# A change to a kernel

A Trainium2 kernel in raw Bass. Each change is traced through the code before it is run; then its result is given, and at the end why.

## The inputs

From the reference program:

~~~python
D_MODEL = 1024
BATCH = 1
SEQ = 128
DEPTH = 2
DEC_BATCH = 1
DEC_SEQ = 256
PAST_LEN = 128
GRID_W = 64
BLOCK = 128
ROPE_BASE = 10000.0
EPS = 1e-6
NEG_INF = -1e30
N_MOD = 6
POOL_WINDOWS = (2, 4, 8, 16)
POOL_GROUPS = 4
POOL_GROUP_DIM = 128
POOL_WIDTH = POOL_GROUPS * POOL_GROUP_DIM
SWA_HEADS = 8
SWA_KV_HEADS = 2
SWA_GROUP = SWA_HEADS // SWA_KV_HEADS
SWA_HEAD_DIM = 64
SWA_WINDOW = 128
MLA_HEADS = 8
MLA_Q_RANK = 384
MLA_KV_RANK = 256
MLA_NOPE_DIM = 64
MLA_ROPE_DIM = 32
MLA_QK_DIM = MLA_NOPE_DIM + MLA_ROPE_DIM
MLA_V_DIM = 64
N_BRANCHES = 3
BRANCH_A_WIDTH = POOL_WIDTH
BRANCH_B_WIDTH = SWA_HEADS * SWA_HEAD_DIM
BRANCH_C_WIDTH = MLA_HEADS * MLA_V_DIM
IN_WIDTHS = (POOL_WIDTH, SWA_HEADS * SWA_HEAD_DIM, SWA_KV_HEADS * SWA_HEAD_DIM,
             SWA_KV_HEADS * SWA_HEAD_DIM, MLA_Q_RANK, MLA_KV_RANK, MLA_ROPE_DIM,
             N_BRANCHES * D_MODEL)
IN_WIDTH = sum(IN_WIDTHS)
N_EXPERTS = 16
EXPERT_HIDDEN = 1024
CAPACITY_FACTOR = 2
~~~

The reference program's inputs, by name, type and shape:

~~~text
x_prompt: float32 [1, 128, 1024]
x_sample: float32 [1, 256, 1024]
cache_swa_k: float32 [1, 2, 128, 2, 64]
cache_swa_v: float32 [1, 2, 128, 2, 64]
cache_mla_ckv: float32 [1, 2, 128, 256]
cache_mla_krope: float32 [1, 2, 128, 32]
c: float32 [1, 1024]
c_ctx: float32 [1024]
w_mod: float32 [2, 1024, 6144]
b_mod: float32 [2, 6144]
norm1_g: float32 [2, 1024]
norm2_g: float32 [2, 1024]
w_in: float32 [2, 1024, 5024]
pool_w: float32 [2, 4, 128, 128]
pool_scale: float32 [2, 512]
swa_q_g: float32 [2, 64]
swa_k_g: float32 [2, 64]
sink: float32 [2, 8]
mla_q_norm_g: float32 [2, 384]
w_q_b: float32 [2, 384, 768]
mla_kv_norm_g: float32 [2, 256]
w_kv_b: float32 [2, 256, 1024]
mla_q_g: float32 [2, 96]
mla_k_g: float32 [2, 96]
w_br_a: float32 [2, 512, 1024]
w_br_b: float32 [2, 512, 1024]
w_br_c: float32 [2, 512, 1024]
w_out: float32 [2, 1024, 1024]
w_router: float32 [2, 1024, 16]
w_gate: float32 [2, 16, 1024, 1024]
w_up: float32 [2, 16, 1024, 1024]
w_down: float32 [2, 16, 1024, 1024]
~~~

## The kernel

This version passes the check below. Parts that the changes do not touch are left out, as marked.

~~~python
from contextlib import ExitStack
import numpy as np
import concourse.bass as bass
from concourse import mybir
F32 = mybir.dt.float32
ALU = mybir.AluOpType
ACT = mybir.ActivationFunctionType
AX = mybir.AxisListType.X
P = 128
D = 1024
KB = D // P
L = 2
T = 3
TOK = T * P
EPS = 1e-6
SH, SD = 8, 64
MH, MQ, NOPE, ROPE, MV = 8, 96, 64, 32, 64
# ... lines 18 to 22 left out
NP = NE // 2
NM = (SH + MH) // 2
UNIT = 2048
RING = 8
RINGX = 16
EARLY = (8, 10, 12)
DOUBLES = EARLY + (0, 2, 4, 6) + (14,)
# ... lines 30 to 36 stand in the diff
          ("slotno", 2 * SLOTS), ("band", 2 * P), ("ropes", 2 * 2 * SD), ("ropem", 2 * 2 * ROPE)]
CONST = {}
_at = 0
# ... lines 40 to 83 left out
            out[g, t0:t0 + n] = 1.0 / (np.clip(t + w // 2, 0, n) - np.clip(t - w // 2, 0, n))
    return out.reshape(1, 4 * TOK)
FRONT, BACK = tuple(range(KB // 2)), tuple(range(KB // 2, KB))
# ... lines 87 to 100 stand in the diff
            use(("seg", s, t), 3 * s + t)
    for k, i in enumerate((1, 3)):
        use(("mod", i), 6 + k)
# ... lines 104 to 108 left out
    use(("mod", 6), 1)
# ... lines 110 to 115 left out
    use(("mod", 7), 7)
# ... lines 117 to 121 left out
    for i in (8, 9):
        use(("mod", i), (7, 0)[i % 2])
# ... lines 124 to 144 left out
    for i in (4, 5):
        use(("mod", i), i - 1)
# ... lines 147 to 153 left out
    for name, b in ((("wo", 0, 1), 5), (("wo", 1, 1), 6), (("wo", 0, 2), 7), (("xt", 1, 0), 0), (("xt", 1, 1), 1),
                    (("wo", 1, 2), 5), (("rpart", 1), 2), (("wo", 0, 0), 6), (("xt", 2, 0), 0), (("xt", 2, 1), 1),
                    (("route", 1), 3), (("rpart", 2), 2), (("wo", 1, 0), 7), (("route", 2), 3), (("xt", 0, 0), 5),
                    (("afft", 0), 4), (("mod", 10), 6), (("xt", 0, 1), 5), (("mod", 11), 7), (("rpart", 0), 4),
                    (("route", 0), 6), (("slt", 0), 5), (("afft", 1), 6), (("slt", 1), 7), (("modb", 10, 0), 5),
                    (("modb", 11, 0), 4)):
        use(name, b)
    count, where = [0] * 8, {}
    for name, bank in uses:
# ... lines 163 to 169 stand in the diff
GROUP = [3, 3, 3, 3, 10, 2, 2, 8]
NG = NP // 2
BANKS = [m + NG * k for m, k in zip(MIXED, GROUP)]
def plan_units():
    units = []
    for i in (0, 2):
        units += [("mod", i, 0), ("mod", i, 1)]
    units += [("seg", 0, 0)]
    for i in (1, 3):
        units += [("mod", i, 0), ("mod", i, 1)]
# ... lines 180 to 182 left out
    for i in (6, 7):
        units += [("mod", i, 0), ("mod", i, 1)]
    units += [("wq", 0, 0), ("wq", 1, 0)]
    for i in (8, 9):
        units += [("mod", i, 0), ("mod", i, 1)]
    units += [("wkv", 0, 0)]
    for b in range(3):
        if b == 2:
            for i in (4, 5):
                units += [("mod", i, 0), ("mod", i, 1)]
# ... lines 193 to 223 left out
def hybrid_step(nc, a, outs):
    with ExitStack() as ctx:
        def sb(name, shape):
            return ctx.enter_context(nc.sbuf_tensor(name, shape, F32))
        def sem(name):
            return ctx.enter_context(nc.semaphore(name))
        x = sb("x", [P, T, D])
        hT = sb("hT", [P, KB, TOK])
        xn = sb("xn", [P, T, D])
# ... lines 233 to 249 left out
        rstd = sb("rstd", [P, 98])
# ... lines 251 to 305 left out
        selT = view(17536, TOK)
        hidT = view(17920, KB, P)
        osb = view(18944, D)
# ... lines 309 to 317 left out
        bank = [ctx.enter_context(nc.psum_tensor(f"bank{b}", [P, 512], F32)) for b in range(8)]
# ... lines 319 to 334 left out
        bank_full = [sem(f"bank_full{b}") for b in range(8)]
        bank_read = [sem(f"bank_read{b}") for b in range(8)]
        landed = [sem(f"landed{s}") for s in range(RINGX)]
        first_half_used = sem("first_half_used")
        x_in = sem("x_in")
# ... lines 340 to 342 left out
        out_done = sem("out_done")
# ... lines 344 to 350 left out
        xss_ready = sem("xss_ready")
        var_ready = sem("var_ready")
        rstd_ready = sem("rstd_ready")
        xn_ready = sem("xn_ready")
# ... lines 355 to 380 left out
        gsel_ready = sem("gsel_ready")
        vsel_ready = sem("vsel_ready")
        xcur_ready = sem("xcur_ready")
# ... lines 384 to 390 stand in the diff
            e.wait_ge(bank_full[b], n + 1)
            return bank[b]
        def wait_read(e, l, name):
            b, n = turn(l, name)
            e.wait_ge(bank_read[b], n + 1)
        def read(l, name, ins):
            b, _ = turn(l, name)
            ins.then_inc(bank_read[b], 1)
        def in_pair(l, b, gr, c, k):
            return l * BANKS[b] + MIXED[b] + gr * GROUP[b] + c * PAIR[b] + k
        def for_groups(e, body):
# ... lines 402 to 407 stand in the diff
        def steps(e, s):
            count = [0]
            def step(ins):
# ... lines 411 to 419 left out
        def row_of(i):
            return g2slot[:, (i - 8) * 512:(i - 7) * 512] if i in (8, 9) else modrow[:, MODROW[i], :]
# ... lines 422 to 424 left out
        def _(sp):
            sp.dma_start(cond, a["condT"]).then_inc(const_in, 16)
            sp.dma_start(const[:, :], a["const"]).then_inc(const_in, 16)
            sp.dma_start(cols[:, :, :], a["cols"]).then_inc(const_in, 16)
            sp.dma_start(x[:, 0, :], a["x_prompt"][0]).then_inc(x_in, 16)
            sp.dma_start(x[:, 1:3, :], a["x_sample"][0].rearrange("(t p) d -> p t d", p=P)).then_inc(x_in, 16)
            def wait_pair(l, gr, c, j):
                g, h = j // 2, j % 2
                if h == 0:
                    sp.wait_ge(first_half_used, l * HALVES + len(FIRSTS) + 6 * (2 * gr + c) + g + 1)
                else:
                    b = (0, 1, 2, 3, 5, 6)[g]
                    sp.wait_ge(bank_full[b], in_pair(l, b, gr, c, PROJECT[b]) + 1)
            def wait_mixing(l, u):
                if u in FIRST_AT:
                    sp.wait_ge(first_half_used, l * HALVES + FIRST_AT[u] + 1)
                else:
                    wait_full(sp, l, last_group(u))
# ... lines 443 to 447 left out
            def load_early(l):
                wait_full(sp, l, ("o", NM - 1))
                for j in range(len(EARLY)):
                    load_double(l, 0, j)
            def load_group(l, gr, first):
                for j in range(len(EARLY) if first else 0, 24):
# ... lines 454 to 458 left out
                    elif s >= RING:
                        sp.wait_ge(x_mixed, 3 * (l + 1))
                        sp.wait_ge(xss_ready, 6 * (l + 1))
# ... lines 462 to 466 left out
            for l in range(L):
                for n, u in enumerate(UNITS):
# ... lines 469 to 471 left out
                    elif l > 0:
                        wait_pair(l - 1, NG - 1, 1, 12 - ND + DOUBLES.index(s - s % 2))
                    width = unit_width(u)
                    sp.dma_start(ring[:, s, 0:width], a["w_mix"][l, n, :, 0:width]).then_inc(landed[s], 16)
                    if n == AFTER_ATTENTION:
                        load_early(l)
# ... lines 478 to 487 stand in the diff
            step = steps(pool, pool_step)
            step(nc.gpsimd.memset(mhalf[:, :], -0.5))
            nc.gpsimd.memset(wrout[:, :, :], 0.0).then_inc(pads_zero, 1)
            events = [0]
            def power(c0, n):
                events[0] += 1
                pool.wait_ge(var_ready, events[0])
                nc.gpsimd.tensor_tensor(rstd[:, c0:c0 + n], var[:, c0:c0 + n], mhalf[:, 0:n], ALU.pow)\
                    .then_inc(rstd_ready, 1)
            for l in range(L):
                if l == 0:
                    pool.wait_ge(pads_zero, 1)
                else:
                    x_final(pool, l - 1)
                loads = [
# ... lines 503 to 506 left out
                    (kT[:, TOK:512], a["ctx_kT"][l]),
                    (vtok[:, 3, :], a["ctx_v"][l]),
                    (ckvT[:, :, TOK:512], a["ctx_ckvT"][l].rearrange("(k p) t -> p k t", p=P)),
# ... lines 510 to 516 stand in the diff
                    pool.dma_start(dst, src).then_inc(layer_in, 16)
                for lo, hi in ((0, 8), (136, 152), (408, 416)):
                    step(nc.gpsimd.memset(upad[:, :, lo:hi], 0.0))
                for t in range(T):
                    power(3 + 8 * t, 8)
                for t in range(T):
                    power(27 + 4 * t, 4)
                pool.wait_ge(layer_in, 16 * NLOAD * (l + 1))
                for g in range(4):
                    wait_read(pool, l, ("u", g))
                    src, w = upad[:, g, :], 1
                    for k in range(g + 1):
                        dst = win[:, k % 2, :]
# ... lines 530 to 532 left out
                        step(nc.gpsimd.tensor_tensor(dst[:, lo:hi], src[:, lo - back:hi - back],
                                                     src[:, lo + ahead:hi + ahead], ALU.add))
                        src, w = dst, 2 * w
# ... lines 536 to 541 left out
                for t in range(T):
                    power(39 + 8 * t, 8)
# ... lines 544 to 546 left out
                pool.dma_start(gb, a["b_mod"][l, 2 * D:3 * D].partition_broadcast(P)).then_inc(gate_row_in, 16)
                pool.dma_start(g2slot[:, :], a["b_mod"][l, 5 * D:6 * D].partition_broadcast(P)).then_inc(gate_row_in, 16)
# ... lines 549 to 558 left out
                pool.wait_ge(gsel_ready, 3 * (l * NG + 1))
                values(0, 0)
                pool.wait_ge(bank_full[BANK_Y], in_pair(l, BANK_Y, 0, 0, 0) + 1)
                values(0, 1)
                with pool.Fori(1, NG) as gr:
                    pool.wait_ge(gsel_ready, 3 * (l * NG + gr + 1))
                    pool.wait_ge(bank_full[BANK_Y], in_pair(l, BANK_Y, gr - 1, 1, 0) + 1)
                    values(gr, 0)
                    pool.wait_ge(bank_full[BANK_Y], in_pair(l, BANK_Y, gr, 0, 0) + 1)
                    values(gr, 1)
        @block.scalar
        def _(act):
# ... lines 571 to 573 left out
            F(cs[:, :, :], cond, ACT.Tanh, scale=0.5).then_inc(cond_tanh, 1)
            sq = [0]
            def square(src, c0, n, more):
# ... lines 577 to 579 left out
                dst = sqb[:, b, c0:c0 + n]
                if len(src.shape) == 3:
                    dst = dst.rearrange("p (h d) -> p h d", d=src.shape[2])
                ins = F(dst, src, ACT.Square)
                if more:
                    step(ins)
                else:
                    ins.then_inc(sq_ready, 1)
# ... lines 588 to 593 stand in the diff
                    xs[0] += 1
            xs = [0]
            def mod_row(l, i):
                ps = wait_full(act, l, ("mod", i))
                read(l, ("mod", i), F(row_of(i), ps[:, :], ACT.Copy))
            def h_evac(l, name, kb):
                k = 0
                ps = wait_full(act, l, (name, kb))
                step(F(hT[:, kb, 0:P], ps[:, 0:P], ACT.Identity, scale=amp[k][:, kb, 0:1], bias=shift[k][:, kb, 0:1]))
                read(l, (name, kb), F(hT[:, kb, P:TOK], ps[:, P:TOK], ACT.Identity, scale=amp[k][:, kb, 1:2],
                                      bias=shift[k][:, kb, 1:2]))
            def h_raw(l, kb):
                ps = wait_full(act, l, ("h1", kb))
                ins = F(hT[:, kb, :], ps[:, 0:TOK], ACT.Copy)
                read(l, ("h1", kb), ins)
                wait_read(act, l, ("h1", kb))
            def h_scale(l, kb):
                for k, (lo, hi) in enumerate(((0, P), (P, TOK))):
                    F(hT[:, kb, lo:hi], hT[:, kb, lo:hi], ACT.Identity, scale=amp[0][:, kb, k:k + 1],
                      bias=shift[0][:, kb, k:k + 1]).then_inc(back_ready, 1)
            def exps(l, m, j):
                scale = SD ** -0.5 if m < SH // 2 else MQ ** -0.5
                act.wait_ge(negm_ready, 16 * l + 2 * m + j + 1)
                sa, _ = turn(l, ("sa", m, j))
                sbk, _ = turn(l, ("sb", m, j))
                step(F(prob[:, j, 0:P], bank[sa][:, 0:P], ACT.Exp, bias=negm[:, j, 0:1], scale=scale,
                       accum_out=rsum[:, j, 0:1]))
                read(l, ("sa", m, j), F(prob[:, j, P:512], bank[sa][:, P:512], ACT.Exp, bias=negm[:, j, 1:2], scale=scale,
# ... lines 622 to 625 left out
                read(l, ("sb", m, j), F(prob[:, j, 512:896], bank[sbk][:, 0:TOK], ACT.Exp, bias=negm[:, j, 2:3],
                                        scale=scale, accum_out=rsum[:, j, 2:3]))
            def gate_tanh(l, b, j):
                ps = wait_full(act, l, ("gate", b, j))
                if 8 * b + j >= 2:
# ... lines 631 to 648 stand in the diff
                for kb in BACK[1::2]:
                    h_scale(l, kb)
                for t in range(T):
# ... lines 652 to 658 left out
                for t in range(T):
                    ps = wait_full(act, l, ("seg", 2, t))
                    step(F(qctok[:, t, 256:QR], ps[:, 0:P], ACT.Copy))
                    c0 = 27 + 4 * t
                    act.wait_ge(cseg_read, 3 * l + t + 1)
                    step(F(yaT[:, 0, 0:QR], qctok[:, t, :], ACT.Square, accum_out=ss[:, c0 + 2:c0 + 3]))
                    step(F(yaT[:, 1, 0:KVR], ps[:, P:QR], ACT.Square, accum_out=ss[:, c0 + 3:c0 + 4]))
# ... lines 666 to 669 left out
                for g in range(4):
                    ps = wait_full(act, l, ("u", g))
                    step(F(upad[:, g, 8:8 + P], ps[:, 0:P], ACT.Copy))
                    read(l, ("u", g), F(upad[:, g, 152:408], ps[:, P:TOK], ACT.Copy))
                mod_row(l, 6)
                for dst, src, s in ((outs[2][0, l], ktok[:, 0, :], ktok_ready), (outs[3][0, l], vtok[:, 0, :], None),
                                    (outs[4][0, l], ckvtok[:, 0, :], ckvtok_ready), (outs[5][0, l], kr[:, 0, :], None)):
                    if s is not None:
                        act.wait_ge(s, 3 * l + 1)
                    act.dma_start(dst, src).then_inc(cache_out, 16)
# ... lines 680 to 741 left out
                def square_x(t):
                    act.wait_ge(x_mixed, 3 * l + TURN[t] + 1)
                    act.wait_ge(xss_ready, xs[0])
                    F(junk, x[:, t, :], ACT.Square, accum_out=ss[:, 95 + t:96 + t]).then_inc(xss_ready, 1)
# ... lines 746 to 756 left out
                def normal_x(t):
                    act.wait_ge(rstd_ready, NPOW * (l + 1) - T + TURN[t] + 1)
                    F(xn[:, t, :], x[:, t, :], ACT.Copy, scale=rstd[:, 95 + t:96 + t]).then_inc(xn2_ready, 1)
# ... lines 760 to 778 left out
                def gathered(gr):
                    for b in (0, 2):
                        act.wait_ge(bank_full[b], in_pair(l, b, gr, 0, 0) + 1)
                        for i in range(2):
# ... lines 783 to 786 left out
                            F(xcur[:, kb, :, CP:USED], v[:, :, CP:USED], ACT.Identity, scale=amp[k][:, kb, 1:2],
                              bias=shift[k][:, kb, 1:2]).then_inc(xcur_ready if i == 0 else bank_read[b], 1)
                def group_step(gr, more):
                    for c in range(2):
                        for h in range(2):
                            b = BANK_G[h]
                            act.wait_ge(bank_full[b], in_pair(l, b, gr, c, PROJECT[b]) + 1)
                            F(th[:, h, :], bank[b][:, :], ACT.Tanh, scale=0.5).then_inc(th_ready, 1)
                        for h in range(2):
                            act.wait_ge(bank_full[BANK_T], in_pair(l, BANK_T, gr, c, h) + 1)
                            F(hidT[:, 4 * h:4 * h + 4, :], bank[BANK_T][:, :].rearrange("p (b t) -> p b t", t=P), ACT.Copy)\
                                .then_inc(bank_read[BANK_T], 1)
                        act.wait_ge(bank_full[BANK_Y], in_pair(l, BANK_Y, gr, c, 0) + 1)
                        F(selT, bank[BANK_Y][:, 0:TOK], ACT.Copy).then_inc(bank_read[BANK_Y], 1)
# ... lines 801 to 806 left out
        def _(dve):
# ... lines 808 to 811 left out
            def variance(c0, n, width, last=True):
                ins = V.tensor_scalar(var[:, c0:c0 + n], ss[:, c0:c0 + n], 1.0 / width, EPS, ALU.mult, ALU.add)
                if last:
                    ins.then_inc(var_ready, 1)
                else:
                    step(ins)
            def wait_rstd():
                ev[0] += 1
                dve.wait_ge(rstd_ready, ev[0])
            def reduce_squares(h, d, c0):
                dve.wait_ge(sq_ready, sq[0] + 1)
                V.reduce_sum(ss[:, c0:c0 + h], sqb[:, sq[0] % 2, 0:h * d].rearrange("p (h d) -> p h d", d=d), axis=AX)\
# ... lines 824 to 826 left out
            def rotate(v, heads, width, table, last):
# ... lines 828 to 836 left out
                    o5 = rb.rearrange("p h (x y f) -> p h x y f", y=2, f=q)[:, :, :, half, :]
                    s5 = sin[:, :, half, :].unsqueeze(1).to_broadcast([P, heads, 2, q])
                    step(V.tensor_tensor(o5, v5, s5, ALU.mult))
# ... lines 840 to 849 stand in the diff
                v = ps[:, 0:4 * n].rearrange("p (b s) -> p b s", s=2)
                b0, g0 = COL_B + 24 * k, (COL_N1, COL_N2)[k]
                def col(c):
                    return cols[:, l, c + lo:c + hi].unsqueeze(2).to_broadcast([P, n, 2])
                step(V.tensor_tensor(shift[k][:, lo:hi, :], v[:, 0:n, :], col(b0), ALU.add))
                b, c = turn(l, ("modcol", name))
                V.tensor_tensor(amp[k][:, lo:hi, :], v[:, n:2 * n, :], col(b0 + KB), ALU.add).then_inc(bank_read[b], 1)
                dve.wait_ge(bank_read[b], c + 1)
                step(V.tensor_scalar(amp[k][:, lo:hi, :], amp[k][:, lo:hi, :], 1.0, None, ALU.add))
                V.tensor_tensor(amp[k][:, lo:hi, :], amp[k][:, lo:hi, :], col(g0), ALU.mult).then_inc(cols_ready, 1)
                dve.wait_ge(cols_ready, 3 * l + count)
            def h_raw(l, kb):
                ps = wait_full(dve, l, ("h1", kb))
                read(l, ("h1", kb), V.tensor_copy(hT[:, kb, :], ps[:, 0:TOK]))
                wait_read(dve, l, ("h1", kb))
            def h_scale(l, kb):
                for k, (lo, hi) in enumerate(((0, P), (P, TOK))):
                    V.tensor_scalar(hT[:, kb, lo:hi], hT[:, kb, lo:hi], amp[0][:, kb, k:k + 1], shift[0][:, kb, k:k + 1],
                                    ALU.mult, ALU.add).then_inc(back_ready, 1)
            def h_evac(l, name, kb):
                k = 0
                ps = wait_full(dve, l, (name, kb))
                step(V.tensor_scalar(hT[:, kb, 0:P], ps[:, 0:P], amp[k][:, kb, 0:1], shift[k][:, kb, 0:1], ALU.mult, ALU.add))
                read(l, (name, kb), V.tensor_scalar(hT[:, kb, P:TOK], ps[:, P:TOK], amp[k][:, kb, 1:2], shift[k][:, kb, 1:2],
                                                    ALU.mult, ALU.add))
            def merge(l, b, j):
                ps = wait_full(dve, l, ("br", b, j))
                wait_read(dve, l, ("gate", b, j))
                dst = merged[:, j, :] if b == 0 else gated
                V.scalar_tensor_tensor(dst, tanh_g[:, j % 2, :], 1.0, ps[:, 0:TOK], ALU.add, ALU.mult)\
                    .then_inc(bank_read[turn(l, ("br", b, j))[0]], 1)
                wait_read(dve, l, ("br", b, j))
                if b:
                    V.tensor_tensor(merged[:, j, :], merged[:, j, :], gated, ALU.add).then_inc(merged_ready, 1)
# ... lines 884 to 886 left out
            def maxima(l, m, j):
                sa, sbk = wait_full(dve, l, ("sa", m, j)), wait_full(dve, l, ("sb", m, j))
                if m < SH // 2:
                    step(V.tensor_tensor(sa[:, 256:TOK], sa[:, 256:TOK], band[:, 0, :], ALU.add))
                    step(V.tensor_tensor(sbk[:, 0:P], sbk[:, 0:P], band[:, 1, :], ALU.add))
# ... lines 892 to 900 left out
            def divide(l, m, j):
                wait_read(dve, l, ("sb", m, j))
                den = rsum[:, j, :]
                if m < SH // 2:
                    dve.wait_ge(sink_ready, SH * l + 2 * m + j + 1)
                    step(V.tensor_tensor(esink[:, j, :], esink[:, j, :], rsum[:, j, :], ALU.add))
# ... lines 907 to 909 left out
                    V.tensor_scalar(prob[:, j, lo:hi], prob[:, j, lo:hi], rinv[:, j, n:n + 1], None, ALU.mult)\
                        .then_inc(prob_ready, 1)
            dve.wait_ge(cond_tanh, 1)
# ... lines 913 to 927 stand in the diff
                dve.wait_ge(layer_in, 16 * NLOAD * (l + 1))
                step(V.tensor_scalar(negsink[:, :], rows[:, ROW_SINK:NROW], -1.0, None, ALU.mult))
                def row(c, heads, width):
                    return rows[:, c:c + width].unsqueeze(1).to_broadcast([P, heads, width])
                for t in range(T):
                    reduce_squares(SH, SD, 3 + 8 * t)
                    variance(3 + 8 * t, 8, SD)
                for t in range(T):
                    wait_rstd()
                    q = qtok[:, t, :].rearrange("p (h d) -> p h d", d=SD)
                    b, n = turn(l, ("seg", 0, t))
                    V.tensor_tensor(qtok[:, t, :].rearrange("p (b j d) -> p j b d", j=2, d=SD),
                                    bank[b][:, :].rearrange("p (j b d) -> p j b d", j=2, d=SD),
                                    rstd[:, 3 + 8 * t:11 + 8 * t].rearrange("p (j b) -> p j b", j=2).unsqueeze(3)
                                    .to_broadcast([P, 2, 4, SD]), ALU.mult)\
                        .then_inc(bank_read[b], 1)
                    dve.wait_ge(bank_read[b], n + 1)
# ... lines 945 to 950 left out
                for t in range(T):
                    c0 = 27 + 4 * t
                    reduce_squares(2, SD, c0)
                    dve.wait_ge(dseg_read, 4 * l + t + 1)
                    variance(c0, 2, SD, False)
                    variance(c0 + 2, 1, QR, False)
                    variance(c0 + 3, 1, KVR)
                for t in range(T):
                    c0 = 27 + 4 * t
# ... lines 960 to 963 left out
                    V.tensor_tensor(k, bank[b][:, 0:P].rearrange("p (h d) -> p h d", d=SD),
                                    rstd[:, c0:c0 + 2].unsqueeze(2).to_broadcast([P, 2, SD]), ALU.mult)\
                        .then_inc(bank_read[b], 1)
                    dve.wait_ge(bank_read[b], n + 1)
# ... lines 968 to 979 left out
                    dve.sem_inc(bank_read[b], 1)
# ... lines 981 to 987 left out
                def key_stats(t):
                    c0 = 63 + 8 * t
# ... lines 990 to 992 left out
                def query(t):
                    c0 = 39 + 8 * t
# ... lines 995 to 998 left out
                    for h in range(2):
                        b, n = turn(l, ("wq", h, t))
                        V.tensor_tensor(v[:, 4 * h:4 * h + 4, :], bank[b][:, 0:QR].rearrange("p (h d) -> p h d", d=MQ),
                                        rstd[:, c0 + 4 * h:c0 + 4 * h + 4].unsqueeze(2).to_broadcast([P, 4, MQ]),
                                        ALU.mult).then_inc(bank_read[b], 1)
                        dve.wait_ge(bank_read[b], n + 1)
# ... lines 1005 to 1010 left out
                def key(t):
                    c0 = 63 + 8 * t
# ... lines 1013 to 1015 left out
                    for h in range(2):
                        b, n = turn(l, ("wkv", t, h))
                        dve.wait_ge(v_read, 8 * l + 2 * t + h + 1)
                        V.tensor_tensor(v[:, 4 * h:4 * h + 4, 0:NOPE],
                                        bank[b][:, :].rearrange("p (h c) -> p h c", c=P)[:, :, 0:NOPE],
                                        rstd[:, c0 + 4 * h:c0 + 4 * h + 4].unsqueeze(2).to_broadcast([P, 4, NOPE]),
                                        ALU.mult).then_inc(bank_read[b], 1)
                        dve.wait_ge(bank_read[b], n + 1)
# ... lines 1024 to 1062 left out
                for j in range(KB):
                    merge(l, 2, j)
                    if j < 2:
                        i, c = 4 + j, j * 512
                        for v in range(2):
                            ps = wait_full(dve, l, ("modb", i, v))
                            V.tensor_tensor(g1b[:, v, c:c + 512], ps[:, :], gb[:, c:c + 512], ALU.add)\
                                .then_inc(bank_read[turn(l, ("modb", i, v))[0]], 1)
# ... lines 1071 to 1075 left out
                def add_mixed(n, t):
                    ps = wait_full(dve, l, ("wo", n, t))
                    V.tensor_tensor(wtmp[:, n, :], ps[:, :], g1b[:, min(t, 1), n * 512:(n + 1) * 512], ALU.mult)\
                        .then_inc(bank_read[turn(l, ("wo", n, t))[0]], 1)
                    wait_read(dve, l, ("wo", n, t))
                    xs = x[:, t, n * 512:(n + 1) * 512]
# ... lines 1082 to 1087 left out
                def x_variance(t):
                    dve.wait_ge(xss_ready, 6 * l + 4 + TURN[t])
# ... lines 1090 to 1094 left out
                def logits(t):
# ... lines 1096 to 1098 left out
                    V.scalar_tensor_tensor(logit[:, t, :], ps[:, 0:NE], rstd[:, 95 + t:96 + t], rcon[:, min(t, 1), :],
                                           ALU.mult, ALU.add).then_inc(bank_read[b], 1)
                    dve.wait_ge(bank_read[b], n + 1)
# ... lines 1102 to 1162 left out
                for i in (10, 11):
                    ps = wait_full(dve, l, ("modb", i, 0))
                    c = (i - 10) * 512
                    V.tensor_tensor(g2slot[:, c:c + 512], ps[:, :], g2slot[:, c:c + 512], ALU.add)\
                        .then_inc(bank_read[turn(l, ("modb", i, 0))[0]], 1)
                k = 1
                def gathered(gr):
                    for b in (1, 3):
                        dve.wait_ge(bank_full[b], in_pair(l, b, gr, 0, 0) + 1)
                        for i in range(2):
                            kb = 2 * b + i
                            v = bank[b][:, i * 256:(i + 1) * 256].rearrange("p (e s) -> p e s", s=SLOTS)
                            V.tensor_scalar(xcur[:, kb, :, 0:CP], v[:, :, 0:CP], amp[k][:, kb, 0:1], shift[k][:, kb, 0:1],
                                            ALU.mult, ALU.add).then_inc(xcur_ready, 1)
# ... lines 1177 to 1183 stand in the diff
                        b = BANK_G[h]
                        V.scalar_tensor_tensor(th[:, h, :], th[:, h, :], 1.0, bank[b][:, :], ALU.add, ALU.mult)\
                            .then_inc(bank_read[b], 1)
                        dve.wait_ge(bank_read[b], in_pair(l, b, gr, c, PROJECT[b]) + 1)
                        b = BANK_U[h]
                        dve.wait_ge(bank_full[b], in_pair(l, b, gr, c, PROJECT[b]) + 1)
                        V.scalar_tensor_tensor(th[:, h, :], th[:, h, :], 0.5, bank[b][:, :], ALU.mult, ALU.mult)\
# ... lines 1191 to 1215 stand in the diff
        @block.tensor
        def _(pe):
            mm = nc.tensor.matmul
            turn_over = nc.tensor.transpose
            def begin(l, name):
                b, n = turn(l, name)
                if n:
                    pe.wait_ge(bank_read[b], n)
                return bank[b]
            def done(l, name, ins):
                ins.then_inc(bank_full[turn(l, name)[0]], 1)
# ... lines 1227 to 1230 left out
            def mod(l, i, halves=(0, 1)):
                ps = begin(l, ("mod", i)) if 0 in halves else bank[turn(l, ("mod", i))[0]]
                for h in halves:
                    arrived(l, ("mod", i, h))
                    w = unit_view(("mod", i, h))
                    for q in range(4):
                        ins = mm(ps[32 * q:32 * q + 32, :], cs[:, 4 * h + q, :], w[:, q, :], start=(h == 0), stop=(h == 1))
                    if h == 0:
                        ins.then_inc(first_half_used, 1)
                    else:
                        done(l, ("mod", i), ins)
            def mod_cols(l, k, i, j, last):
                wait_read(pe, l, ("mod", i))
                ps = bank[turn(l, ("modcol", k))[0]]
                for c in range(4):
                    ins = mm(ps[:, 8 * j + 2 * c:8 * j + 2 * c + 2], row_of(i)[:, c * P:(c + 1) * P], pair,
                             start=True, stop=True)
# ... lines 1248 to 1259 stand in the diff
                    if m < SH // 2:
                        return qT[SD * j:SD * j + SD, m, :], kT[SD * j:SD * j + SD, :]
                    return qmT[0:MQ, 2 * (m - 4) + j, :], kmT[0:MQ, 2 * (m - 4) + j, :]
                for j in range(2):
                    q, k = operands(j)
                    mm(both[j][0][:, 0:P], q[:, 0:P], k[:, 0:P], start=True, stop=True)
                for j in range(2):
                    q, k = operands(j)
                    done(l, ("sa", m, j), mm(both[j][0][:, P:512], q[:, P:2 * P], k[:, P:512], start=True, stop=True))
                for j in range(2):
                    q, k = operands(j)
                    done(l, ("sb", m, j), mm(both[j][1][:, 0:TOK], q[:, 2 * P:TOK], k[:, P:512], start=True, stop=True))
            def gate(l, b, j):
                ps = begin(l, ("gate", b, j))
                for h in range(2):
# ... lines 1275 to 1277 left out
                    for q in range(4):
                        ins = mm(ps[:, 0:TOK], w[:, q, (j % 4) * P:(j % 4 + 1) * P], hT[:, 4 * h + q, :],
# ... lines 1280 to 1282 left out
                done(l, ("gate", b, j), ins)
            def branch(l, b, j):
                ps = begin(l, ("br", b, j))
# ... lines 1286 to 1306 left out
            def values(l, m):
# ... lines 1308 to 1313 left out
                for j in range(2):
                    mm(o[SD * j:SD * j + SD, 0:P], v(0, j), probT[:, j, 0, :], start=True, stop=True)
                for t in range(3):
                    for j in range(2):
                        ins = mm(o[SD * j:SD * j + SD, P:TOK], v(1 + t, j),
                                 probT[:, j, 1 + 2 * t:3 + 2 * t, :].rearrange("p a b -> p (a b)"),
                                 start=(t == 0), stop=(t == 2))
                done(l, ("o", m), ins)
            pe.wait_ge(const_in, 48)
            pe.wait_ge(cond_ready, 1)
            for l in range(L):
                def segment(s, h, tiles):
# ... lines 1326 to 1328 left out
                    for t in tiles:
                        ps = begin(l, ("seg", s, t)) if h == 0 else bank[turn(l, ("seg", s, t))[0]]
                        for q in range(4):
                            if s == 0 and t == 0:
                                if h == 0:
                                    wait_read(pe, l, ("h1", q))
                                elif q == 0:
                                    pe.wait_ge(back_ready, 8 * (l + 1))
                            ins = mm(ps[:, 0:n], hT[:, 4 * h + q, t * P:(t + 1) * P], w[:, q, 0:n],
                                     start=(h == 0 and q == 0), stop=(h == 1 and q == 3))
                        if h == 0 and t == 2:
                            ins.then_inc(first_half_used, 1)
# ... lines 1341 to 1353 stand in the diff
                begin(l, ("modcol", 2))
                mod_cols(l, 2, 1, 0, False)
                mod_cols(l, 2, 3, 1, True)
# ... lines 1357 to 1361 left out
                for g in range(4):
                    ps = begin(l, ("u", g))
                    for h in range(2):
                        arrived(l, ("seg", 3, h))
                        w = unit_view(("seg", 3, h))
                        for q in range(4):
                            ins = mm(ps[:, 0:TOK], w[:, q, g * P:(g + 1) * P], hT[:, 4 * h + q, :],
# ... lines 1369 to 1371 left out
                    done(l, ("u", g), ins)
                mod(l, 6)
                for t in range(T):
                    ps = begin(l, ("tq", t))
# ... lines 1376 to 1378 left out
                    done(l, ("tq", t), ins)
                for t in range(T):
                    ps = begin(l, ("tkc", t))
# ... lines 1382 to 1462 left out
                for j in range(KB):
                    gate(l, 2, j)
                    branch(l, 2, j)
                    if j < 2:
                        wait_read(pe, l, ("mod", 4 + j))
# ... lines 1468 to 1518 left out
                def gate_row(i):
                    wait_read(pe, l, ("mod", i))
                    ps = begin(l, ("modb", i, 0))
                    done(l, ("modb", i, 0), mm(ps[:, :], pickslot, modrow[:, i % 2, :], start=True, stop=True))
                def gather_sample(gr, bs):
                    pe.wait_ge(gsel_ready, 3 * (l * NG + gr) + 2)
                    for b in bs:
                        pe.wait_ge(bank_read[b], in_pair(l, b, gr, 0, 0))
# ... lines 1527 to 1533 left out
                def gather_prompt(gr):
                    pe.wait_ge(gsel_ready, 3 * (l * NG + gr + 1))
                    for b in range(4):
# ... lines 1537 to 1541 left out
                        ins.then_inc(bank_full[b], 1)
# ... lines 1543 to 1562 left out
                mod(l, 10)
                turn_x(0, 1)
                mod(l, 11, (0,))
                router(0)
                mod(l, 11, (1,))
# ... lines 1568 to 1572 left out
                turn_slots(1, 0, 1)
                gather_sample(0, (3,))
                pe.wait_ge(xn2_ready, 3 * l + 3)
# ... lines 1576 to 1582 stand in the diff
                        begin_pair(b, PROJECT[b])
                        for h in range(2):
                            j = 12 * c + 2 * g + h
                            s = DOUBLES[j % ND]
                            pe.wait_ge(landed[s], 16 * (l * LANDS[s] + LANDED[s] + gr * (24 // ND) + j // ND + 1))
                            for q in range(4):
                                for e in range(2):
                                    w = expert_slot(s + e)
                                    ins = mm(bank[b][64 * e:64 * e + 64, :], lhs(e, 4 * h + q), w[:, q, :],
# ... lines 1592 to 1594 left out
                        ins.then_inc(bank_full[b], 1)
                    if c == 0:
                        pe.wait_ge(xcur_ready, (l * NG + gr + 1) * 12)
                        for b in range(4):
                            begin_pair(b, 1)
# ... lines 1600 to 1602 left out
                    for h in range(2):
                        begin_pair(BANK_T, h)
                        b = BANK_U[h]
                        pe.wait_ge(bank_read[b], in_pair(l, b, gr, c, PROJECT[b]) + 1)
                        for k in range(4):
                            ins = turn_over(bank[BANK_T][:, k * P:(k + 1) * P], th[:, h, k * P:(k + 1) * P], ident)
                        ins.then_inc(bank_full[BANK_T], 1)
                    begin_pair(BANK_Y, 0)
                    pe.wait_ge(vsel_ready, l * 2 * NP + 2 * (2 * gr + c) + 2)
                    for t in range(T):
                        ins = turn_over(bank[BANK_Y][:, t * P:(t + 1) * P], vsel[:, t, :], ident)
                    ins.then_inc(bank_full[BANK_Y], 1)
                    if more:
# ... lines 1616 to 1634 stand in the diff
def mixing_units(v):
    out = np.zeros((L, NU, P, UNIT), np.float32)
    for n, (kind, i, h) in enumerate(UNITS):
        half = slice(h * 512, (h + 1) * 512)
        if kind == "mod":
            w = v["w_mod"][:, half, i * 512:(i + 1) * 512]
        elif kind == "seg":
            c0, c1 = ((512, 1024), (1024, 1536), (1536, 1952), (0, 512))[i]
            w = np.zeros((L, 512, 512), np.float32)
            w[:, :, 0:c1 - c0] = v["w_in"][:, half, c0:c1]
# ... lines 1645 to 1648 left out
        elif kind == "gate":
            c0 = 1952 + i[0] * D + i[1] * 512
            w = v["w_in"][:, half, c0:c0 + 512]
        elif kind == "br":
            w = v[("w_br_a", "w_br_b", "w_br_c")[i[0]]][:, :, i[1] * 512:(i[1] + 1) * 512]
            if i[0] == 1:
                w = w.reshape(L, 2, 4, SD, 512).transpose(0, 2, 1, 3, 4).reshape(L, 512, 512)
# ... lines 1656 to 1658 left out
        out[:, n, :, 0:k * width] = w.reshape(L, k, P, width).transpose(0, 2, 1, 3).reshape(L, P, k * width)
    return out
def expert_units(v):
    out = np.empty((L, NP, 6, 2, P, 2, 4, 512), np.float32)
# ... lines 1663 to 1666 left out
def kernel(**inputs):
# ... lines 1668 to 1692 left out
    outs = [nc.dram_tensor(f"out_{i}", s, F32, kind="ExternalOutput").ap() for i, s in enumerate(OUTPUTS)]
# ... lines 1694 to 1699 left out
~~~

## The check

Each version is built for the chip and then run in the instruction-level simulator with its race detector on. The run must end, and the outputs must be finite and agree with the reference within bounds. A version can fail by a data race, a semaphore race, a deadlock, NaN or inf, wrong values, a read of memory that it has not written, or a refusal by the build. The simulator fills memory that was never written with NaN and refuses most reads of bytes that still belong to an earlier tile.

## Change 1, to the kernel above

~~~diff
--- before.py
+++ after.py
@@ -30,7 +30,7 @@
 ND = len(DOUBLES)
 NEG = -1e30
 NLOAD = 8
-NPOW = 17
+NPOW = 19
 COL_B, COL_N1, COL_N2, COL_PS, NCOL = 0, 48, 56, 64, 68
 ROW_QG, ROW_KG, ROW_QCG, ROW_KVG, ROW_MQG, ROW_MKG, ROW_SINK, NROW = 0, 64, 128, 512, 768, 864, 960, 968
 _sizes = [("ident", P), ("ones", P), ("pick0", P), ("pick1", P), ("pickslot", P), ("pair", 2), ("fold", NE),
@@ -87,14 +87,14 @@
 MODROW = {0: 0, 2: 1, 1: 0, 3: 1, 6: 0, 7: 1, 4: 0, 5: 1, 10: 0, 11: 1}
 TILES = (1, 2, 0)
 TURN = {t: n for n, t in enumerate(TILES)}
-def plan_banks():
+def plan_banks(l):
     uses = []
     def use(name, bank):
         uses.append((name, bank))
     for k, i in enumerate((0, 2)):
         use(("mod", i), k)
     use(("modcol", 0), 2)
-    for kb in BACK + FRONT:
+    for kb in (FRONT + BACK if l else BACK + FRONT):
         use(("h1", kb), 4 + kb % 4)
     for s in range(2):
         for t in range(T):
@@ -163,7 +163,8 @@
         where[name] = (bank, count[bank])
         count[bank] += 1
     return where, count
-WHERE, MIXED = plan_banks()
+WHERE, MIXED = zip(*(plan_banks(l) for l in range(L)))
+MIXED = MIXED[0]
 BANK_G, BANK_U, BANK_D, BANK_T, BANK_Y = (0, 2), (1, 3), (5, 6), 4, 7
 PROJECT = {0: 1, 1: 1, 2: 1, 3: 1, 5: 0, 6: 0}
 PAIR = [1, 1, 1, 1, 5, 1, 1, 4]
@@ -384,7 +385,7 @@
         th_ready = sem("th_ready")
         block = ctx.enter_context(nc.Block())
         def turn(l, name):
-            b, n = WHERE[name]
+            b, n = WHERE[l][name]
             return b, l * BANKS[b] + n
         def wait_full(e, l, name):
             b, n = turn(l, name)
@@ -402,6 +403,10 @@
             with e.Fori(0, NG - 1) as gr:
                 body(gr, True)
             body(NG - 1, False)
+        def x_added(e, l, n, t):
+            i = 3 * n + t
+            b = (BANK_Y, BANK_T)[i % 2]
+            e.wait_ge(bank_read[b], in_pair(l, b, NG - 1, 1, i // 2 + (2 if b == BANK_T else 1)) + 1)
         def x_final(e, l):
             for b in (BANK_T, BANK_Y):
                 e.wait_ge(bank_read[b], (l + 1) * BANKS[b])
@@ -478,10 +483,12 @@
                 load_group(l, 0, True)
                 with sp.Fori(1, NG) as gr:
                     load_group(l, gr, False)
-            x_final(sp, L - 1)
-            sp.dma_start(outs[0][0], x[:, 0, :]).then_inc(out_done, 16)
-            sp.dma_start(outs[1][0].rearrange("(t p) d -> p t d", p=P), x[:, 1:3, :]).then_inc(out_done, 16)
-            sp.wait_ge(out_done, 32)
+            for n in range(2):
+                for t in range(T):
+                    x_added(sp, L - 1, n, t)
+                    dst = outs[0][0] if t == 0 else outs[1][0, (t - 1) * P:t * P]
+                    sp.dma_start(dst[:, n * 512:(n + 1) * 512], x[:, t, n * 512:(n + 1) * 512]).then_inc(out_done, 16)
+            sp.wait_ge(out_done, 96)
             sp.wait_ge(cache_out, 64 * L)
         @block.gpsimd
         def _(pool):
@@ -510,7 +517,8 @@
                     (kr[:, 3, :], a["ctx_kr"][l]),
                 ]
                 assert len(loads) == NLOAD
-                power(0, 3)
+                for t in range(T):
+                    power(t, 1)
                 if l == 0:
                     pool.wait_ge(landed[slot_of(UNITS[5])], 16)
                 for dst, src in loads:
@@ -588,6 +596,10 @@
                     sq[0] += 1
             def x_stats(l, c0):
                 for t in range(T):
+                    if l == 0:
+                        act.wait_ge(x_in, 16 if t == 0 else 32)
+                    else:
+                        x_added(act, l - 1, 1, t)
                     if xs[0]:
                         act.wait_ge(xss_ready, xs[0])
                     F(junk, x[:, t, :], ACT.Square, accum_out=ss[:, c0 + t:c0 + t + 1]).then_inc(xss_ready, 1)
@@ -631,18 +643,18 @@
                     act.wait_ge(merged_ready, 24 * l + 8 * b + j - 1)
                 read(l, ("gate", b, j), F(tanh_g[:, j % 2, :], ps[:, 0:TOK], ACT.Tanh, scale=0.5))
             for l in range(L):
+                x_stats(l, 0)
                 if l == 0:
-                    act.wait_ge(x_in, 32)
-                else:
-                    x_final(act, l - 1)
-                x_stats(l, 0)
-                mod_row(l, 0)
-                for kb in BACK[1::2]:
-                    h_raw(l, kb)
-                mod_row(l, 2)
+                    mod_row(l, 0)
+                    for kb in BACK[1::2]:
+                        h_raw(l, kb)
+                    mod_row(l, 2)
                 act.wait_ge(cols_ready, 3 * l + 1)
                 for kb in FRONT[1::2]:
                     h_evac(l, "h1", kb)
+                if l > 0:
+                    for kb in BACK[1::2]:
+                        h_raw(l, kb)
                 for i in (1, 3):
                     mod_row(l, i)
                 act.wait_ge(cols_ready, 3 * l + 2)
@@ -840,10 +852,12 @@
                 last(V.tensor_tensor(v, ra, rb, ALU.add))
             def heads_norm(v, src, r0, heads, width):
                 step(V.tensor_tensor(v, src, rstd[:, r0:r0 + heads].unsqueeze(2).to_broadcast([P, heads, width]), ALU.mult))
-            def normalise(l, c0):
-                for t in range(T):
-                    V.tensor_scalar(xn[:, t, :], x[:, t, :], rstd[:, c0 + t:c0 + t + 1], None, ALU.mult)\
-                        .then_inc(xn_ready, 1)
+            def normalise(t):
+                wait_rstd()
+                V.tensor_scalar(xn[:, t, :], x[:, t, :], rstd[:, t:t + 1], None, ALU.mult).then_inc(xn_ready, 1)
+            def mod_row(l, i):
+                ps = wait_full(dve, l, ("mod", i))
+                read(l, ("mod", i), V.tensor_copy(row_of(i), ps[:, :]))
             def mod_cols(l, k, name, lo, hi, count):
                 ps = wait_full(dve, l, ("modcol", name))
                 n = hi - lo
@@ -913,15 +927,28 @@
             step(V.scalar_tensor_tensor(cs[:, :, :], cs[:, :, :], 1.0, cond, ALU.add, ALU.mult))
             V.tensor_scalar(cs[:, :, :], cs[:, :, :], 0.5, None, ALU.mult).then_inc(cond_ready, 1)
             for l in range(L):
-                dve.wait_ge(xss_ready, 6 * l + 3)
-                variance(0, 3, D)
-                wait_rstd()
-                normalise(l, 0)
-                for kb in BACK[0::2]:
-                    h_raw(l, kb)
+                def first_variance(t):
+                    dve.wait_ge(xss_ready, 6 * l + t + 1)
+                    variance(t, 1, D)
+                if l > 0:
+                    mod_row(l, 0)
+                first_variance(0)
+                first_variance(1)
+                normalise(0)
+                if l > 0:
+                    mod_row(l, 2)
+                first_variance(2)
+                normalise(1)
+                normalise(2)
+                if l == 0:
+                    for kb in BACK[0::2]:
+                        h_raw(l, kb)
                 mod_cols(l, 0, 0, 0, KB // 2, 1)
                 for kb in FRONT[0::2]:
                     h_evac(l, "h1", kb)
+                if l > 0:
+                    for kb in BACK[0::2]:
+                        h_raw(l, kb)
                 mod_cols(l, 0, 2, KB // 2, KB, 2)
                 for kb in BACK[0::2]:
                     h_scale(l, kb)
@@ -1177,7 +1204,7 @@
                             V.tensor_scalar(xcur[:, kb, :, CP:USED], v[:, :, CP:USED], amp[k][:, kb, 1:2],
                                             shift[k][:, kb, 1:2], ALU.mult, ALU.add)\
                                 .then_inc(xcur_ready if i == 0 else bank_read[b], 1)
-                def pair_step(gr, c, more):
+                def pair_step(gr, c, more, last=False):
                     for h in range(2):
                         n = l * 2 * NP + 4 * gr + 2 * c + h
                         dve.wait_ge(th_ready, n + 1)
@@ -1191,25 +1218,33 @@
                             .then_inc(bank_read[b], 1)
                     if more:
                         gathered(gr + 1)
-                    for n in range(2):
+                    def scale(n):
                         b = BANK_D[n]
                         dve.wait_ge(bank_full[b], in_pair(l, b, gr, c, 0) + 1)
                         V.tensor_tensor(osb[:, n * 512:(n + 1) * 512], bank[b][:, :], g2slot[:, n * 512:(n + 1) * 512],
                                         ALU.mult).then_inc(bank_read[b], 1)
-                    for s in range(6):
-                        n, t = s // 3, s % 3
-                        b = (BANK_Y, BANK_T)[s % 2]
-                        i = in_pair(l, b, gr, c, s // 2 + (2 if b == BANK_T else 1)) + 1
-                        dve.wait_ge(bank_full[b], i)
-                        xs = x[:, t, n * 512:(n + 1) * 512]
-                        V.tensor_tensor(xs, xs, bank[b][:, :], ALU.add).then_inc(bank_read[b], 1)
-                        dve.wait_ge(bank_read[b], i)
+                    def add(n):
+                        for t in range(T):
+                            s = 3 * n + t
+                            b = (BANK_Y, BANK_T)[s % 2]
+                            i = in_pair(l, b, gr, c, s // 2 + (2 if b == BANK_T else 1)) + 1
+                            dve.wait_ge(bank_full[b], i)
+                            xs = x[:, t, n * 512:(n + 1) * 512]
+                            V.tensor_tensor(xs, xs, bank[b][:, :], ALU.add).then_inc(bank_read[b], 1)
+                            dve.wait_ge(bank_read[b], i)
+                    scale(0)
+                    if last:
+                        add(0)
+                    scale(1)
+                    if not last:
+                        add(0)
+                    add(1)
                 def group_step(gr, more):
                     pair_step(gr, 0, False)
                     if more:
                         dve.wait_ge(vsel_ready, l * 2 * NP + 4 * gr + 4)
                         chosen(gr + 1, TILES)
-                    pair_step(gr, 1, more)
+                    pair_step(gr, 1, more, not more)
                 dve.wait_ge(xpad_zero, l + 1)
                 gathered(0)
                 for_groups(dve, group_step)
@@ -1248,12 +1283,13 @@
                 if last:
                     done(l, ("modcol", k), ins)
             def norm_turn(l, name, k, kbs):
-                pe.wait_ge(xn_ready, 3 * l + 3)
-                for kb in kbs:
-                    ps = begin(l, (name, kb))
-                    for t in range(T):
+                for t in range(T):
+                    pe.wait_ge(xn_ready, 3 * l + t + 1)
+                    for kb in kbs:
+                        ps = begin(l, (name, kb)) if t == 0 else bank[turn(l, (name, kb))[0]]
                         ins = turn_over(ps[:, t * P:(t + 1) * P], xn[:, t, kb * P:(kb + 1) * P], ident)
-                    done(l, (name, kb), ins)
+                        if t == T - 1:
+                            done(l, (name, kb), ins)
             def scores(l, m):
                 both = [(begin(l, ("sa", m, j)), begin(l, ("sb", m, j))) for j in range(2)]
                 def operands(j):
@@ -1341,13 +1377,16 @@
                         if h == 1:
                             done(l, ("seg", s, t), ins)
                 mod(l, 0)
-                norm_turn(l, "h1", 0, BACK)
+                if l == 0:
+                    norm_turn(l, "h1", 0, BACK)
                 mod(l, 2)
                 begin(l, ("modcol", 0))
                 mod_cols(l, 0, 0, 0, False)
                 mod_cols(l, 0, 2, 1, True)
                 norm_turn(l, "h1", 0, FRONT)
                 segment(0, 0, range(T))
+                if l > 0:
+                    norm_turn(l, "h1", 0, BACK)
                 mod(l, 1)
                 mod(l, 3)
                 segment(1, 0, (0,))
@@ -1576,7 +1615,7 @@
                 gather_prompt(0)
                 gate_row(10)
                 gate_row(11)
-                def pair_step(gr, c, more):
+                def pair_step(gr, c, more, last=False):
                     def begin_pair(b, k):
                         pe.wait_ge(bank_read[b], in_pair(l, b, gr, c, k))
                     def project(g, b, lhs):
@@ -1616,19 +1655,26 @@
                         gather_sample(gr + 1, range(4))
                         gather_prompt(gr + 1)
                     begin_pair(BANK_T, 2)
-                    for n in range(2):
+                    def project_down(n):
                         project(4 + n, BANK_D[n], lambda e, kb: hidT[:, kb, 64 * e:64 * e + 64])
-                    for s in range(6):
-                        n, t = s // 3, s % 3
-                        if t == 0:
-                            pe.wait_ge(bank_read[BANK_D[n]], in_pair(l, BANK_D[n], gr, c, 0) + 1)
-                        b = (BANK_Y, BANK_T)[s % 2]
-                        begin_pair(b, s // 2 + (2 if b == BANK_T else 1))
-                        mm(bank[b][:, :], selT[:, t * P:(t + 1) * P], osb[:, n * 512:(n + 1) * 512],
-                           start=True, stop=True).then_inc(bank_full[b], 1)
+                    def combine(n):
+                        pe.wait_ge(bank_read[BANK_D[n]], in_pair(l, BANK_D[n], gr, c, 0) + 1)
+                        for t in range(T):
+                            s = 3 * n + t
+                            b = (BANK_Y, BANK_T)[s % 2]
+                            begin_pair(b, s // 2 + (2 if b == BANK_T else 1))
+                            mm(bank[b][:, :], selT[:, t * P:(t + 1) * P], osb[:, n * 512:(n + 1) * 512],
+                               start=True, stop=True).then_inc(bank_full[b], 1)
+                    project_down(0)
+                    if last:
+                        combine(0)
+                    project_down(1)
+                    if not last:
+                        combine(0)
+                    combine(1)
                 def group_step(gr, more):
                     pair_step(gr, 0, False)
-                    pair_step(gr, 1, more)
+                    pair_step(gr, 1, more, not more)
                 for_groups(pe, group_step)
 INPUTS = ["x_prompt", "x_sample", "b_mod", "pool_w", "w_router"]
 OUTPUTS = [(1, P, D), (1, 2 * P, D), (1, L, P, P), (1, L, P, P), (1, L, P, KVR), (1, L, P, ROPE)]
~~~

### Trace

1. The hunks in order.
 - `NPOW` goes from 17 to 19.
 - `plan_banks(l)` puts FRONT before BACK for layer 1. `WHERE` becomes per layer and `MIXED` is taken from layer 0.
 - `turn` indexes `WHERE[l]`.
 - `x_added` waits on `bank_read` of banks 7 and 4 for one (n, t) add.
 - SP writes the outputs in six pieces on `out_done`, with a final wait of 96.
 - Pool runs `power(t, 1)` three times in place of `power(0, 3)`.
 - ACT's `x_stats` waits per tile: `x_in` in layer 0, `x_added` in layer 1.
 - ACT's layer 1 leaves mod rows 0 and 2 to DVE, and handles BACK after FRONT.
 - DVE gains `normalise(t)`, `mod_row` and `first_variance(t)`.
 - DVE's `pair_step` splits into `scale` and `add`, interleaved on the last pair.
 - PE's `norm_turn` becomes t-outer, BACK moves after `segment(0, 0, ...)` in layer 1, and the down projection is interleaved with `combine` on the last pair.

2. Power counts. One power becomes three, so a layer has 17 - 1 + 3 = 19, which matches `NPOW`. DVE issues variance 0 and 1, waits `rstd_ready` for the first, then issues variance 2 and waits for the other two. Pool's `events` runs in the same order over columns 0, 1, 2. In layer 0, `normalise(0)` meets 1 and `normalise(2)` meets 3. Pool does not need variance 2 before serving column 0, so no cycle forms.

3. Bank plan. h1 uses bank 4 + kb % 4, so each of banks 4..7 has one FRONT and one BACK turn in either order. The totals are equal, so `MIXED[0]` serves both layers. In layer 1, kb 0 is turn 0 of bank 4 and kb 4 is turn 1; PE issues FRONT, then BACK. Bank 6 goes to `("mod", 1)` and bank 4 to `("seg", 1, 1)` only after both, as PE issues them.

4. Does the layer 1 order deadlock? PE: mod 0, mod 2, modcol 0, FRONT, `segment(0, 0)`, BACK, mod 1, mod 3. DVE: row 0, statistics, row 2, `mod_cols`, FRONT 0 and 2, BACK 4 and 6, `mod_cols` 2. ACT: statistics, FRONT 1 and 3, BACK 5 and 7, rows 1 and 3. PE's `mod_cols` needs rows 0 and 2 from DVE, and DVE's row 2 needs only mod 2 on bank 1, which PE issues without waiting for `xn_ready`. PE's mod 1 on bank 6 needs kb 6 read, which DVE does before its second `mod_cols`. Every wait points to earlier work.

5. Does DVE's write of `modrow` collide? Row 0 last held mod 10, read by PE in `gate_row(10)`. DVE read the resulting `modb` bank in layer 0 after `bank_full`, so that PE read is past. ACT writes slot 0 again for mod 1 after `cols_ready` 3l + 1, which follows PE's column matmuls. Ordered.

6. `x_added` values. For n = 1, t = 0, 1, 2, i is 3, 4, 5: bank 4 offset 3, bank 7 offset 3, bank 4 offset 4. DVE's add uses the same formula, and offsets 0..1 of bank 4 and 0 of bank 7 are ACT's evacuations. DVE waits after each add, so the n = 0 half of a tile is done before its n = 1 half. After t = 2 the counts reach the ends of `PAIR` 5 and 4, equal to `x_final`. SP's reads wait for exactly the half they copy, and `out_done` 6 * 16 = 96 is waited in full.

7. The removed `x_final(act, l - 1)` also guarded ACT's write of `junk`, which now starts after the first tile's last add, while PE may read `osb` and `selT` for t = 1, 2. The definition of `junk` lies in left-out lines, so an alias cannot be settled here.

8. Last-pair interleave. PE: down 0, combine 0, down 1, combine 1. DVE: scale 0, add 0, scale 1, add 1. Combine 0 waits bank 5 read, given by scale 0. Its third matmul waits the bank 7 read of add s = 0. Scale 1 waits bank 6 full, which PE reaches after combine 0, itself served by add 0. No cycle. `first_half_used` still counts g = 4 before g = 5. Scale 1 writes osb columns 512..1023 while PE reads 0..511, which are disjoint.

9. PE's t-outer `norm_turn` calls `begin` at t = 0 for four kbs on four different banks, and `done` only at t = 2. Transposes write 128-column pieces of each bank, with nothing accumulating. `xn_ready` 3l + t + 1 follows DVE's order 0, 1, 2. Closed by those waits.

10. Layer 0 input wait. The loads are
`sp.dma_start(x[:, 0, :], a["x_prompt"][0]).then_inc(x_in, 16)` and
`sp.dma_start(x[:, 1:3, :], ...).then_inc(x_in, 16)`, issued back to back with no wait between. The old code waited `x_in` for 32, both transfers together. The new line is `act.wait_ge(x_in, 16 if t == 0 else 32)`, followed by the Square that reads `x[:, 0, :]`. Can 16 be met without the first transfer?

11. The Trainium skill's DMA page says a DMA's 16 increments come from up to 16 engines finishing independently, that completion is not FIFO per issuing engine, and that with two DMAs in flight on one semaphore a wait for the first's count can be filled by early completions of the second. Eight increments from each transfer, or sixteen from the second, reach 16 while part of tile 0 is missing. Being on one SP queue does not order them. Do ACT's earlier printed waits cover it? `cond_tanh` work depends on `cond` alone, and no printed line makes ACT or SP see tile 0 landed separately.

12. Of the other shared DMA semaphores with a printed wait, these reach a full total: `const_in` 48 on PE, `layer_in` 16 * NLOAD * (l + 1), `out_done` 96, `cache_out` 64 * L. Only the new `x_in` value 16 stops between two unordered transfers.

13. Weighing. The layer 1 reordering and the last-pair interleave close by their counts; the `junk` alias stays open on hidden lines. The partial wait on `x_in` is structural and comes at the very start of layer 0: a wait that increments of either transfer can meet. The forecast is a semaphore race at that wait, with the unordered read of tile 0 as its consequence.

Verdict before the run: it fails with a semaphore race (chance of passing: 17 in 100).

### Result

The version failed with a semaphore race.

~~~text
SemaphoreRace: Activation (I-1189) waits for semaphore $133 x_in >= 16, which can be met by SP (I-55) (incremented it to 16) and also by SP (I-56) (incremented it to 32): on hardware the wait may pass after either.
~~~

## Trying a fix

Steps 10 and 11 found it: SP's I-55 and I-56 are the prompt and sample loads, both raising `x_in`, so Activation's I-1189 wait for 16 names neither. Tile 0 needs its own semaphore; waiting for 32 would also do, but would drop the early start on tile 0.

~~~diff
--- before.py
+++ after.py
@@ -339,4 +339,5 @@
         first_half_used = sem("first_half_used")
         x_in = sem("x_in")
+        x_prompt_in = sem("x_prompt_in")
         const_in = sem("const_in")
         layer_in = sem("layer_in")
@@ -432,5 +433,5 @@
             sp.dma_start(const[:, :], a["const"]).then_inc(const_in, 16)
             sp.dma_start(cols[:, :, :], a["cols"]).then_inc(const_in, 16)
-            sp.dma_start(x[:, 0, :], a["x_prompt"][0]).then_inc(x_in, 16)
+            sp.dma_start(x[:, 0, :], a["x_prompt"][0]).then_inc(x_prompt_in, 16)
             sp.dma_start(x[:, 1:3, :], a["x_sample"][0].rearrange("(t p) d -> p t d", p=P)).then_inc(x_in, 16)
             def wait_pair(l, gr, c, j):
@@ -598,5 +599,5 @@
                 for t in range(T):
                     if l == 0:
-                        act.wait_ge(x_in, 16 if t == 0 else 32)
+                        act.wait_ge(x_prompt_in if t == 0 else x_in, 16)
                     else:
                         x_added(act, l - 1, 1, t)
~~~

Each load now raises its own semaphore to 16 once, so each wait can be met by one transfer only. Tiles 1 and 2 share the sample load and its count. One more semaphore is taken, and a left-out wait for `x_in` at 32 would hang, though none is printed. The larger risk is a hidden second fault: `junk` may alias bytes still read in the last pair. The printed counts otherwise close, so a pass is likelier. Chance of passing: 77 in 100.

The patched version passed the check.

The pass confirms that a semaphore per load removes the reported race, and that no left-out line of this version hung on `x_in` at 32. ACT still starts on tile 0 before the sample load is waited for; the patch gives up nothing of the change but takes one more semaphore. The feared `junk` fault did not show in the simulator; the patched version was not run on a chip. No other place to mend is printed.

## Why change 1 failed

The deciding rule is that a count shared by two unordered transfers tells which of them landed only at its full total. The Trainium skill's DMA page gives the ground: their increments come from engines that finish independently. Before the change, `act.wait_ge(x_in, 32)` protected the Square.

A chip could be harmed: the Square of `x[:, 0, :]` may read stale bytes; that page reports stale reads on trn2 from this pattern. This kernel's failing version was not run on a chip.

The trace in hindsight. Steps 10 and 11 decided it, and step 12 rightly set the full totals apart. One example in step 11 is false: "sixteen from the second" cannot reach 16 while part of tile 0 is missing. Both loads spread 128 partitions over the same 16 engines, and on each engine the second load's increment lands only after every earlier write of that engine, the first load's data among them. Eight increments from each load remain possible, and they are enough for the race. Step 5 is incomplete: "Row 0 last held mod 10, read by PE in `gate_row(10)`" covers only slot 0. Row 2 uses slot 1, last held by mod 11, which the step did not check; `gate_row(11)` and DVE's read of its bank order it likewise. Step 4 lists DVE's statistics before row 2, but `first_variance(2)`, `normalise(1)` and `normalise(2)` come after `mod_row(l, 2)`; no cycle forms from that. Step 7 left `junk` open on left-out lines; the patched version keeps those early starts in layer 1, so the simulator's check did not object to them. The pass likewise supports steps 3, 4, 6, 8 and 9 in the simulator only.

To carry over. When one wait on a semaphore shared by several DMAs in flight is split into per-transfer waits, check for each wait that every increment it does not count is ordered after the wait or after the increments it counts; otherwise the value does not say which transfer landed. Where a transfer has to be told apart and no such order exists, give it its own semaphore, or issue the next transfer only after a wait for the first one's full count.
